# A change to a kernel

A Trainium2 kernel in raw Bass. Each change is traced through the code before it is run; then its result is given, and at the end why.

## The inputs

From the reference program:

~~~python
D_MODEL = 1024
BATCH = 1
SEQ = 512
DEPTH = 2
DEC_BATCH = 1
DEC_SEQ = 32
PAST_LEN = 128
CHUNK = 64
N_EVEN = (DEPTH + 1) // 2
N_ODD = DEPTH // 2
ALPHA = (2 * DEPTH) ** 0.25
BETA = (8 * DEPTH) ** -0.25
LN_EPS = 1e-5
D_MIX = D_MODEL
GLA_HEADS = 4
GLA_DV = D_MIX // 2 // GLA_HEADS
GLA_DK = GLA_DV // 2
GLA_GATE_RANK = 16
GLA_GATE_TAU = 16.0
POOL_GROUPS = 4
POOL_WIDTH = D_MIX // 2
POOL_CH = POOL_WIDTH // POOL_GROUPS
POOL_WINDOWS = (2, 4, 8, 16)
POOL_HIST = 15
D_IN_EVEN = 2 * GLA_HEADS * GLA_DK + 2 * GLA_HEADS * GLA_DV + GLA_GATE_RANK + POOL_WIDTH
MLA_HEADS = 8
MLA_NOPE = 64
MLA_ROPE = 32
MLA_V = 64
MLA_Q_RANK = 256
MLA_KV_RANK = 128
ROPE_THETA = 10000.0
ATTN_Q_BLOCK = 128
MLA_SCALE = (MLA_NOPE + MLA_ROPE) ** -0.5
GMLP_GROUPS = 4
GMLP_WIDTH = D_MIX - MLA_HEADS * MLA_V
GMLP_CH = GMLP_WIDTH // GMLP_GROUPS
GMLP_CHUNK = 128
D_IN_ODD = MLA_Q_RANK + MLA_KV_RANK + MLA_ROPE + 2 * GMLP_WIDTH
N_GROUPS = 4
EXPERTS_PER_GROUP = 8
TOP_K = 2
~~~

The reference program's inputs, by name, type and shape:

~~~text
x_prompt: float32 [1, 512, 1024]
x_sample: float32 [1, 32, 1024]
state_gla: float32 [1, 1, 4, 64, 128]
state_pool: float32 [1, 1, 15, 512]
cache_mla_ckv: float32 [1, 1, 128, 128]
cache_mla_kpe: float32 [1, 1, 128, 32]
w_in_even: float32 [1, 1024, 2064]
w_gate_up: float32 [1, 16, 256]
b_gate: float32 [1, 256]
gla_norm_g: float32 [1, 128]
pool_w: float32 [1, 4, 128, 128]
pool_scale: float32 [1, 512]
w_out_even: float32 [1, 1024, 1024]
w_in_odd: float32 [1, 1024, 1440]
mla_q_norm_g: float32 [1, 256]
mla_w_uq: float32 [1, 256, 768]
mla_kv_norm_g: float32 [1, 128]
mla_w_uk: float32 [1, 128, 512]
mla_w_uv: float32 [1, 128, 512]
gmlp_norm_g: float32 [1, 512]
gmlp_norm_b: float32 [1, 512]
gmlp_ws: float32 [1, 4, 128, 128]
gmlp_bs: float32 [1, 4, 128]
w_out_odd: float32 [1, 1024, 1024]
ln_mix_g: float32 [2, 1024]
ln_mix_b: float32 [2, 1024]
router_group_w: float32 [2, 1024, 4]
router_group_b: float32 [2, 4]
router_expert_w: float32 [2, 1024, 32]
router_expert_b: float32 [2, 32]
expert_w1: float32 [2, 32, 1024, 256]
expert_w3: float32 [2, 32, 1024, 256]
expert_w2: float32 [2, 32, 256, 1024]
ln_ffn_g: float32 [2, 1024]
ln_ffn_b: float32 [2, 1024]
~~~

## The kernel

This version passes the check below. Parts that the changes do not touch are left out, as marked.

~~~python
import concourse.bass as bass
from concourse import mybir
from contextlib import ExitStack
import numpy as np
F32 = mybir.dt.float32
I32 = mybir.dt.int32
U32 = mybir.dt.uint32
ALU = mybir.AluOpType
ACT = mybir.ActivationFunctionType
AX = mybir.AxisListType
P = 128
DM = 1024
KT = DM // P
SEQ, DEC, PAST = 512, 32, 128
TOK = SEQ + DEC
ROWS = [128, 128, 128, 128, 32]
NT = len(ROWS)
# ... lines 18 to 20 left out
NE, DE = 32, 256
NG, EPG = 4, 8
# ... lines 23 to 27 left out
BIG = 1e30
HALF = DM // 2
MH, MN, MR, MV = 8, 64, 32, 64
QW, QR = MN + MR, 256
AW, MW = QR + P + MR, 512
SCALE = float((MN + MR) ** -0.5)
# ... lines 34 to 61 left out
        before = (i[:, None] - P) > (i[None, :] - w)
# ... lines 63 to 76 left out
    at, places = 0, {}
# ... lines 78 to 90 left out
        at, width = self.places[name]
        return self.tile[:, at:at + width]
class Stage(ExitStack):
# ... lines 94 to 96 left out
    def sb(self, name, shape, dt=F32):
        return self.enter_context(self.nc.sbuf_tensor(self.prefix + name, shape, dt))
    def sem(self, name):
        self.sems.append(self.nc.alloc_semaphore(self.prefix + "s_" + name))
        return self.sems[-1]
    def __exit__(self, *exc):
        out = super().__exit__(*exc)
        if exc[0] is None and self.sems:
# ... lines 105 to 109 left out
        self.sem, self.n = sem, 0
# ... lines 111 to 114 left out
class Norm:
    def __init__(self, nc, sb, sem, name):
        self.nc = nc
        self.g, self.b = sb(name + "_g", [P, DM]), sb(name + "_b", [P, DM])
        self.st, self.mv = sb(name + "_st", [P, 2, 12]), sb(name + "_mv", [P, 2, 2])
        self.ve, self.rstd = (sb(name + s, [P, 2]) for s in ("_ve", "_rstd"))
        self.var, self.root, self.centred, self.scaled, self.done = (sem(name + s) for s in ("_var", "_root", "_centred", "_scaled", "_done"))
        self.chain = Chain(sem(name + "_dve"))
# ... lines 123 to 128 stand in the diff
        self.link(dve, ins)
# ... lines 130 to 141 stand in the diff
        A.activation(self.rstd[0:n, i:i + 1], self.ve[0:n, i:i + 1], ACT.Sqrt).then_inc(self.root, 1)
    def pool(self, pool, t, n, src, dst):
        G, i = self.nc.gpsimd, t % 2
        if t < NT - 1:
            pool.wait_ge(self.root, t + 1)
            pool.wait_ge(self.centred, t + 1)
            G.tensor_scalar(src[0:n, :], src[0:n, :], self.rstd[0:n, i:i + 1], None, ALU.mult).then_inc(self.scaled, 1)
            pool.wait_ge(self.scaled, t + 1)
            G.tensor_tensor(dst[0:n, :], src[0:n, :], self.b[0:n, :], ALU.add).then_inc(self.done, 1)
class Weights(Stage):
    W13, W2 = KT * 2 * DE, 2 * DM
    def __init__(self, nc, S, layer):
        super().__init__(nc, f"w{layer}_")
        self.S, self.layer, self.more = S, layer, None
# ... lines 156 to 185 left out
        for h, bank in enumerate((lower, upper)):
# ... lines 187 to 198 left out
        ins = V.scalar_tensor_tensor(s[0:n, cols], x_tok[0:n, t, cols], ALPHA, y, ALU.mult, ALU.add)
    return ins
def even_mixer(nc, S, W):
    bank, x_tok, ident = S.bank, S.x_tok, S.ident("ident")
# ... lines 203 to 207 left out
    with Stage(nc, "m0_") as ctx:
        sb, sem = ctx.sb, ctx.sem
# ... lines 210 to 244 left out
        catT = sb("catT", [P, KT, P])
        s = sb("s", [P, DM])
        ln = Norm(nc, sb, sem, "mix")
        x_in, c_in, g_in, small = sem("x_in"), sem("c_in"), sem("g_in"), sem("small")
# ... lines 249 to 252 left out
        p_z, d_la, p_b, d_q, p_s, d_s = sem("p_z"), sem("d_la"), sem("p_b"), sem("d_q"), sem("p_s"), sem("d_s")
        p_k2, a_k2, p_mix, a_mix, p_pool, a_pool = sem("p_k2"), sem("a_k2"), sem("p_mix"), sem("a_mix"), sem("p_pool"), sem("a_pool")
        p_sps, p_oc, d_st, d_o, p_c, a_c = sem("p_sps"), sem("p_oc"), sem("d_st"), sem("d_o"), sem("p_c"), sem("a_c")
        p_y, d_y, a_gate, d_gate, a_exp, d_d, a_sq, d_sq, a_rs = (sem(x) for x in ("p_y", "d_y", "a_gate", "d_gate", "a_exp", "d_d", "a_sq", "d_sq", "a_rs"))
# ... lines 257 to 261 left out
        D = S.d
        @block.sync
        def _(sp):
            sp.dma_start(x_tok[:, 0:2, :], D["x_prompt"][0, 0:256, :].rearrange("(t p) d -> p t d", p=P)).then_inc(x_in, 16)
            sp.dma_start(S.ident.tile[:], S.ident.source).then_inc(c_in, 16)
            sp.dma_start(x_tok[:, 2:4, :], D["x_prompt"][0, 256:512, :].rearrange("(t p) d -> p t d", p=P)).then_inc(x_in, 16)
            sp.dma_start(x_tok[0:DEC, 4, :], D["x_sample"][0]).then_inc(x_in, 16)
# ... lines 269 to 275 left out
            for t, dst in ((3, S.o["gla_state_prompt"]), (4, S.o["gla_state_sample"])):
                sp.wait_ge(d_st, CDONE[t + 1])
                src = state if t == 3 else state_s
                for h in range(2):
                    sp.dma_start(dst[0, 0].rearrange("(m h) k v -> h k m v", h=2)[h], src[64 * h:64 * h + 64, :, h, :]).then_inc(S.out_done, 16)
            for t in range(NT):
                sp.wait_ge(ln.done, t + 1)
                n = ROWS[t]
                sp.dma_start(S.x_rows.rearrange("(t h) c -> t (h c)", h=2)[t * P:t * P + n, :], x_tok[0:n, t, :]).then_inc(st_out, 16)
            sp.wait_ge(st_out, 16 * NT)
        @block.scalar
        def _(act):
# ... lines 288 to 290 left out
            act.dma_start(C.tile[:], C.source).then_inc(small, 16)
            act.dma_start(wgu[0:GR, :], D["w_gate_up"][0]).then_inc(small, 16)
            act.dma_start(wgu[GR:GR + 1, :], D["b_gate"][0:1, :]).then_inc(small, 16)
            act.dma_start(pw[:], D["pool_w"][0].rearrange("g c d -> c g d")).then_inc(small, 16)
            act.dma_start(pscale[:], D["pool_scale"]).then_inc(small, 16)
            act.dma_start(gn[:], D["gla_norm_g"][0:1, :].to_broadcast([P, GV])).then_inc(small, 16)
            act.dma_start(hist[:], D["state_pool"][0, 0]).then_inc(small, 16)
            act.wait_ge(d_zero, 3)
            for h in range(2):
                act.dma_start(state_s[64 * h:64 * h + 64, :, h, :], D["state_gla"][0, 0].rearrange("(m h) k v -> h k m v", h=2)[h]).then_inc(small, 16)
            act.dma_start(ln.g[:], D["ln_mix_g"][0:1, :].to_broadcast([P, DM])).then_inc(small, 16)
            act.dma_start(ln.b[:], D["ln_mix_b"][0:1, :].to_broadcast([P, DM])).then_inc(small, 16)
            for i in range(2 * NT):
# ... lines 304 to 306 left out
                A.activation(xT[:, 4 * h:4 * h + 4, t * P:t * P + n], bank[i % 4][:].rearrange("p (k n) -> p k n", k=4)[:, :, 0:n], ACT.Copy).then_inc(a_xT, 1)
# ... lines 308 to 311 left out
            def evacuate(t, c):
                n = ROWS[t]
                act.wait_ge(p_in, 4 * t + c + 1)
                if t >= 2:
# ... lines 316 to 319 left out
                    elif c == 2:
                        act.wait_ge(d_o, t - 1)
                if c == 3 and t >= 3:
                    act.wait_ge(p_mix, t - 1)
                dst = (qk[0:n, t % 2, :], v[0:n, t % 2, :], r[0:n, t % 2, :], xp[0:n, t % 3, :])[c]
                src = bank[c % 2][0:n, :] if t < 4 else bank[0][DEC * c:DEC * (c + 1), :]
                A.activation(dst, src, ACT.Copy).then_inc(in_sb, 1)
            for c in range(4):
                evacuate(0, c)
            for t, n in enumerate(ROWS):
# ... lines 330 to 337 left out
                A.activation(za[0:n, :], zb[0:n, :], ACT.Ln, bias=1.0).then_inc(a_gate, 1)
# ... lines 339 to 347 left out
                A.activation(e1[:, 3, :, 0:n], bT[:, :, 0:n], ACT.Exp).then_inc(a_exp, 1)
# ... lines 349 to 351 left out
                if t >= 1:
                    act.wait_ge(p_c, t)
                A.activation(er[0:n, :], r[0:n, t % 2, :], ACT.Exp, scale=-1.0).then_inc(a_er, 1)
                act.wait_ge(p_k2, t + 1)
                A.activation(k2t[0:n, :], bank[4][0:n, 0:256], ACT.Copy).then_inc(a_k2, 1)
# ... lines 357 to 359 left out
                A.activation(mixT[:, :, 0:n], bank[6][:].rearrange("p (g n) -> p g n", g=4)[:, :, 0:n], ACT.Copy).then_inc(a_mix, 1)
                act.wait_ge(p_pool, t + 1)
                if t >= 1:
                    act.wait_ge(p_y, t)
# ... lines 364 to 369 left out
                for h in range(GH):
                    if h or t:
                        act.wait_ge(a_sq, GH * t + h)
                    A.activation(sq[0:n, :], bank[7][0:n, h * GV:(h + 1) * GV], ACT.Square, accum_out=ssq[0:n, h:h + 1]).then_inc(a_sq, 1)
                act.wait_ge(d_sq, t + 1)
                A.activation(rs[0:n, :], ssq[0:n, :], ACT.Sqrt).then_inc(a_rs, 1)
                act.wait_ge(p_c, t + 1)
                A.activation(catT[:, 0:4, 0:n], bank[6][:].rearrange("p (g n) -> p g n", g=4)[:, :, 0:n], ACT.Copy).then_inc(a_c, 1)
                ln.scalar(act, t, n)
        @block.vector
        def _(dve):
            V = nc.vector
            def link(ins):
                dve.wait_ge(dch.sem, dch.inc(ins))
# ... lines 384 to 388 left out
            dve.wait_ge(small, 176)
            for t, n in enumerate(ROWS):
# ... lines 391 to 420 left out
                V.tensor_tensor(r[0:n, t % 2, :], r[0:n, t % 2, :], er[0:n, :], ALU.mult).then_inc(d_r, 1)
                dve.wait_ge(p_s, t + 1)
# ... lines 423 to 444 left out
                ins.then_inc(d_o, 1)
                if t >= 1:
                    dve.wait_ge(ln.done, t)
                dve.wait_ge(p_y, t + 1)
                link(residual(V, bank[2], bank[3], t, x_tok, s))
                dve.sem_inc(d_y, 1)
                ln.vector(dve, t, n, s, x_tok[:, t, :])
        @block.gpsimd
        def _(pool):
            G = nc.gpsimd
            pool.wait_ge(small, 176)
            for t, n in enumerate(ROWS):
                pool.wait_ge(d_r, t + 1)
                G.tensor_tensor(r[0:n, t % 2, :].rearrange("p (h v) -> p h v", h=GH), r[0:n, t % 2, :].rearrange("p (h v) -> p h v", h=GH),
                                gn[0:n, :].unsqueeze(1).to_broadcast([n, GH, GV]), ALU.mult).then_inc(g_r, 1)
                if t >= 3:
                    pool.wait_ge(in_sb, 4 * t + 4)
                    dst = S.o["pool_state_prompt"] if t == 3 else S.o["pool_state_sample"]
                    pool.dma_start(dst[0, 0], xp[n - 15:n, t % 3, :]).then_inc(S.out_pool, 16)
                ln.pool(pool, t, n, s, x_tok[:, t, :])
            pool.wait_ge(ln.done, NT)
            pool.wait_ge(S.out_pool, 32)
        @block.tensor
        def _(pe):
            T = nc.tensor
# ... lines 470 to 507 left out
            pe.wait_ge(small, 176)
            for t, n in enumerate(ROWS):
# ... lines 510 to 514 left out
                T.matmul(bank[4][0:n, 0:256], gT[0:GR + 1, t * P:t * P + n], wgu[:], start=True, stop=True).then_inc(p_z, 1)
# ... lines 516 to 529 left out
                if t >= 1:
                    pe.wait_ge(a_c, t)
# ... lines 532 to 534 left out
                mm.then_inc(p_s, 1)
# ... lines 536 to 542 left out
                if t >= 1:
                    pe.wait_ge(d_o, t)
# ... lines 545 to 567 left out
                for c in range(nch):
# ... lines 569 to 572 left out
                    for m in range(2):
                        mm = T.matmul(bank[7][c * 64:c * 64 + w_, m * 256:(m + 1) * 256], q2[:, m, c * 64:c * 64 + w_],
                                      st[:, m, :, :], start=False, stop=(c == nch - 1 and m == 1), skip_group_check=True)
# ... lines 576 to 578 left out
                pe.wait_ge(d_o, t + 1)
                pe.wait_ge(a_pool, t + 1)
                for m in range(4):
                    mm = T.transpose(bank[6][:, m * P:m * P + n], co[0:n, m * P:(m + 1) * P], ident[0:n, 0:n])
                mm.then_inc(p_c, 1)
                pe.wait_ge(a_c, t + 1)
                pe.wait_ge(wo_in, 16)
                if t >= 1:
                    pe.wait_ge(d_y, t)
                mm = out_products(T, bank[2], bank[3], t, catT, wo)
                mm.then_inc(p_y, 1)
def odd_mixer(nc, S, W):
    bank, x_tok, ident, D = S.bank, S.x_tok, S.ident("ident"), S.d
    KEYS = SEQ + PAST + DEC
    FIRST, FW = [0, AW, AW + MW], [AW, MW, MW]
# ... lines 594 to 601 stand in the diff
            w = [S.shared[:, KT * FIRST[c]:KT * (FIRST[c] + FW[c])].rearrange("p (k n) -> p k n", k=KT) for c in range(3)]
            at = KT * (FIRST[2] + FW[2])
            xT = S.shared[:, at:at + KT * TOK].rearrange("p (k n) -> p k n", k=KT)
            w_in = [wc.sem(f"w_in{c}") for c in range(3)]
            def load_w(sp):
                win = D["w_in_odd"][0].rearrange("(k p) n -> p k n", p=P)
                for c in range(3):
                    sp.dma_start(w[c], win[:, :, FIRST[c]:FIRST[c] + FW[c]]).then_inc(w_in[c], 16)
            combine(nc, S, 0, (xT, load_w))
# ... lines 611 to 613 left out
            wuq = pb("wuq", [P, 2, MH * QW])
            wuk = pb("wuk", [P, MH * MN])
            wuv = pb("wuv", [P, MH * MV])
# ... lines 617 to 629 left out
            kst = pb("kst", [P, NT + 1, QW])
            rt = pb("rt", [P, 4, MR // 2])
            cqT = pb("cqT", [P, 2, P])
            ckvT = pb("ckvT", [P, KEYS])
            qr = pb("qr", [P, MH, QW])
            qt = pb("qt", [P, 4, MH, MR // 2])
            gv = pb("gv", [P, 2, MW])
            vst = pb("vst", [P, 6])
# ... lines 638 to 644 stand in the diff
            p_small, a_cqT, p_uq, a_q, d_rope, p_qT, a_qT = (sem(x) for x in ("p_small", "a_cqT", "p_uq", "a_q", "d_rope", "p_qT", "a_qT"))
            d_kpe, d_vv, a_vrs, d_vs, g_vn, p_gate, d_gated = (sem(x) for x in ("d_kpe", "d_vv", "a_vrs", "d_vs", "g_vn", "p_gate", "d_gated"))
            p_k, a_k, p_val, d_val, d_zero = sem("p_k"), sem("a_k"), sem("p_val"), sem("d_val"), sem("d_zero")
            dch, ach, gch = Chain(sem("d_chain")), Chain(sem("a_chain")), Chain(sem("g_chain"))
            block = pc.enter_context(nc.Block(no_gpsimd_drain=True))
            @block.sync
            def _(sp):
                for t, n in enumerate(ROWS):
# ... lines 653 to 657 left out
                    sp.dma_start(part(S.o["mla_kpe_" + which]), kst[0:n, t, MN:QW]).then_inc(S.out_done, 16)
                sp.wait_ge(g_vn, NT)
                sp.dma_start(S.o["gmlp_v_sample"][0, 0], gv[0:DEC, (NT - 1) % 2, :]).then_inc(S.out_done, 16)
                sp.wait_ge(S.out_done, S.OUT_ODD)
            @block.scalar
            def _(act):
# ... lines 664 to 670 left out
                act.dma_start(kst[:, NT, MN:QW], D["cache_mla_kpe"][0, 0]).then_inc(cache_in, 16)
                for dst, src in ((qg, D["mla_q_norm_g"][0:1, :].to_broadcast([P, QR])), (kg, D["mla_kv_norm_g"][0:1, :].to_broadcast([P, P])),
# ... lines 673 to 675 left out
                    act.dma_start(dst[:], src).then_inc(small, 16)
                def evacuate(t, c):
                    n, i = ROWS[t], 3 * t + c
                    act.wait_ge(p_in, i + 1)
                    src = bank[i % 2][0:n, 0:FW[c]] if t < 4 else bank[0][DEC * c:DEC * (c + 1), 0:FW[c]]
                    if c == 0:
# ... lines 682 to 684 left out
                        A.activation(lat[0:n, t % 2, :], src, ACT.Copy).then_inc(in_sb, 1)
                    elif c == 1:
                        A.activation(u[0:n, t, :], src, ACT.Gelu_apprx_tanh).then_inc(in_sb, 1)
                    else:
                        if t >= 2:
                            act.wait_ge(p_gate, t - 1)
                        A.activation(gv[0:n, t % 2, :], src, ACT.Gelu_apprx_tanh).then_inc(in_sb, 1)
                def mean_squares(t):
# ... lines 693 to 699 left out
                    A.activation(sq[0:n, 0:P], lat[0:n, t % 2, QR:QR + P], ACT.Square, accum_out=ss[0:n, t % 2, 1:2]).then_inc(a_ss, 1)
# ... lines 701 to 709 left out
                for t, n in enumerate(ROWS):
# ... lines 711 to 717 left out
                    A.activation(cqT[:, :, 0:n], bank[3][:, 0:256].rearrange("p (k n) -> p k n", k=2)[:, :, 0:n], ACT.Copy)
                    A.activation(ckvT[:, KPOS[t]:KPOS[t] + n], bank[3][:, 256:256 + n], ACT.Copy).then_inc(a_cqT, 1)
                    if nxt:
                        evacuate(t + 1, 1)
                    act.wait_ge(p_uq, t + 1)
                    if t >= 1:
                        act.wait_ge(p_qT, t)
                    for h in range(2):
                        ins = A.activation(qr[0:n, 4 * h:4 * h + 4, :].rearrange("p h d -> p (h d)"), bank[4 + h][0:n, 0:4 * QW], ACT.Copy)
                    ins.then_inc(a_q, 1)
                    if nxt:
                        evacuate(t + 1, 2)
# ... lines 730 to 736 stand in the diff
                    keys = slice(0, SEQ) if part == 0 else slice(SEQ, KEYS)
                    width = keys.stop - keys.start
                    act.wait_ge(p_k, i + 1)
                    A.activation(kT[0:MN, 2 * pair, keys], bank[i % 4][0:MN, 0:width], ACT.Copy)
                    A.activation(kT[0:MN, 2 * pair + 1, keys], bank[i % 4][MN:P, 0:width], ACT.Copy).then_inc(a_k, 1)
            @block.vector
            def _(dve):
                V = nc.vector
                def link(ins):
                    dve.wait_ge(dch.sem, dch.inc(ins))
# ... lines 747 to 754 left out
                dve.wait_ge(small, 128)
                def rotated_keys(slot, rows):
                    at = KPOS[slot] if slot < NT else SEQ
                    return V.tensor_copy(kT[MN:QW, :, at:at + rows], bank[3][MN:QW, 384:384 + rows].unsqueeze(1).to_broadcast([MR, MH, rows]))
                def statistics(t):
                    n = ROWS[t]
                    dve.wait_ge(a_ss, t + 1)
                    V.tensor_scalar(ss[0:n, t % 2, 0:1], ss[0:n, t % 2, 0:1], 1.0 / QR, EPS, ALU.mult, ALU.add)
                    link(V.tensor_scalar(ss[0:n, t % 2, 1:2], ss[0:n, t % 2, 1:2], 1.0 / P, EPS, ALU.mult, ALU.add))
                    V.reciprocal(ss[0:n, t % 2, :], ss[0:n, t % 2, :]).then_inc(d_ss, 1)
                    dve.wait_ge(in_sb, 3 * t + 3)
                    link(V.bn_stats(vst[0:n, :], gv[0:n, t % 2, :]))
                    link(V.bn_aggr(vmv[0:n, :], vst[0:n, :]))
                    link(V.tensor_scalar(vve[0:n, :], vmv[0:n, 1:2], EPS, None, ALU.add))
                    V.reciprocal(vve[0:n, :], vve[0:n, :]).then_inc(d_vv, 1)
# ... lines 770 to 777 left out
                for t, n in enumerate(ROWS):
# ... lines 779 to 785 left out
                    V.scalar_tensor_tensor(ckvn[0:n, t, :], lat[0:n, i, QR:QR + P], rs[0:n, i, 1:2], kg[0:n, :], ALU.mult, ALU.mult).then_inc(d_n, 1)
                    at = QR + P
                    rotate((kst[0:n, t, MN:MN + R2], kst[0:n, t, MN + R2:QW]), lat[0:n, i, at:at + R2], lat[0:n, i, at + R2:AW],
                           [rt[0:n, k, :] for k in range(4)], cos, sin).then_inc(d_kpe, 1)
                    dve.wait_ge(a_vrs, t + 1)
                    V.tensor_scalar(gv[0:n, i, :], gv[0:n, i, :], vmv[0:n, 0:1], vrs[0:n, :], ALU.subtract, ALU.mult).then_inc(d_vs, 1)
# ... lines 792 to 794 left out
                    lo, hi = qr[0:n, :, MN:MN + R2], qr[0:n, :, MN + R2:QW]
                    rotate((lo, hi), lo, hi, [qt[0:n, k, :, :] for k in range(4)], cos.unsqueeze(1).to_broadcast([n, MH, R2]),
                           sin.unsqueeze(1).to_broadcast([n, MH, R2])).then_inc(d_rope, 1)
                    dve.wait_ge(p_gate, t + 1)
                    for g in range(4):
                        gs = slice(g * P, (g + 1) * P)
                        ins = V.scalar_tensor_tensor(u[0:n, t, gs], bank[2][0:n, gs], bs[0:n, g:g + 1], u[0:n, t, gs], ALU.add, ALU.mult)
                    ins.then_inc(d_gated, 1)
                dve.wait_ge(p_small, NT + 1)
                V.tensor_copy(ckvT[:, SEQ:SEQ + PAST], bank[3][:, 256:384]).then_inc(d_val, 1)
                rotated_keys(NT, PAST).then_inc(d_val, 1)
                for i, (slot, rows) in enumerate([(t, P) for t in range(4)] + [(4, PAST), (5, DEC)]):
                    dve.wait_ge(p_val, i + 1)
                    V.tensor_copy(val[0:rows, slot, :], bank[4 + i % 4][0:rows, :]).then_inc(d_val, 1)
# ... lines 809 to 820 stand in the diff
                T = nc.tensor
                def project(t, c):
                    n, i = ROWS[t], 3 * t + c
                    if t == 0:
                        pe.wait_ge(w_in[c], 16)
                    if t == 4 and c > 0:
                        return
                    if i >= 2:
                        pe.wait_ge(in_sb, i - 1)
                    if t == 4:
                        for k in range(KT):
                            for g in range(3):
                                mm = T.matmul(bank[0][DEC * g:DEC * (g + 1), 0:FW[g]], xT[:, k, t * P:t * P + n], w[g][:, k, :], start=(k == 0), stop=(k == KT - 1))
                        mm.then_inc(p_in, 3)
                        return
                    for k in range(KT):
                        mm = T.matmul(bank[i % 2][0:n, 0:FW[c]], xT[:, k, t * P:t * P + n], w[c][:, k, :], start=(k == 0), stop=(k == KT - 1))
                    mm.then_inc(p_in, 1)
                def small_transposes(slot, rows, latents):
                    if latents:
                        for k in range(2):
                            T.transpose(bank[3][:, k * P:k * P + rows], cqn[0:rows, slot % 2, k * P:(k + 1) * P], ident[0:rows, 0:rows])
                    T.transpose(bank[3][:, 256:256 + rows], ckvn[0:rows, slot, :], ident[0:rows, 0:rows])
                    T.transpose(bank[3][0:QW, 384:384 + rows], kst[0:rows, slot, :], ident[0:rows, 0:rows]).then_inc(p_small, 1)
# ... lines 845 to 850 left out
                pe.wait_ge(small, 128)
                for t, n in enumerate(ROWS):
# ... lines 853 to 882 left out
                    for h in range(MH):
                        mm = T.transpose(bank[6 + h // 4][0:QW, (h % 4) * P:(h % 4) * P + n], qr[0:n, h, :], ident[0:n, 0:n])
# ... lines 885 to 890 left out
                for i in range(8):
                    pair, part = i // 2, i % 2
                    keys = slice(0, SEQ) if part == 0 else slice(SEQ, KEYS)
# ... lines 894 to 897 left out
                    if i == 2:
                        pe.wait_ge(d_gated, NT)
                    T.matmul(bank[i % 4][:, 0:keys.stop - keys.start], wuk[:, pair * P:(pair + 1) * P], ckvT[:, keys], start=True, stop=True).then_inc(p_k, 1)
                pe.wait_ge(a_qT, NT)
                for i, (at, rows) in enumerate([(0, P), (128, P), (256, P), (384, P), (SEQ, PAST), (SEQ + PAST, DEC)]):
                    if i >= 4:
                        pe.wait_ge(d_val, NT + 2 + i - 3)
                    T.matmul(bank[4 + i % 4][0:rows, :], ckvT[:, at:at + rows], wuv[:], start=True, stop=True).then_inc(p_val, 1)
# ... lines 906 to 928 stand in the diff
                sp.dma_start(wo[:], D["w_out_odd"][0].rearrange("(k p) n -> p k n", p=P)).then_inc(wo_in, 16)
                sp.dma_start(ln.g[:], D["ln_mix_g"][1:2, :].to_broadcast([P, DM])).then_inc(ln_in, 16)
                sp.dma_start(ln.b[:], D["ln_mix_b"][1:2, :].to_broadcast([P, DM])).then_inc(ln_in, 16)
                W.load_first(sp, range(2))
                for t, n in enumerate(ROWS):
# ... lines 934 to 942 stand in the diff
                def scores(i):
                    t, h = items[i]
                    n, first = ROWS[t], KB[t][0][1]
                    if i >= 3:
                        pe.wait_ge(a_p, i - 2)
                    T.matmul(bank[i % 3][0:n, 0:WIDTH[t]], qT[:, h, t * P:t * P + n], kT[:, h, first:first + WIDTH[t]], start=True, stop=True).then_inc(p_s, 1)
# ... lines 949 to 1019 stand in the diff
                def link(ins):
# ... lines 1021 to 1053 stand in the diff
                    if t >= 1:
# ... lines 1055 to 1079 stand in the diff
    layer, place, turn = W.layer, W.place, W.turn
    L = f"l{layer}_"
    with Stage(nc, L) as ctx:
        sb = ctx.sb
        W.more = sb("more", [P, len(EXTRA) * (W.W13 + W.W2)])
        meta = sb("meta", [1, 64], I32)
        gidx = sb("gidx", [P, MAXB + 2], I32)
        sidx = sb("sidx", [P, MAXB + 2], I32)
        with Stage(nc, L) as rc:
            rb, rs = rc.sb, rc.sem
            C = Constants(nc, rc, S, "route", L + "const")
            xT = S.shared[:, 2 * (W.W13 + W.W2):2 * (W.W13 + W.W2) + KT * TOK].rearrange("p (k n) -> p k n", k=KT)
            wr = rb("r_w", [P, KT, NG + NE])
            bias = rb("r_b", [P, NG + NE])
            lT = rb("r_lT", [NG + NE, TOK])
# ... lines 1095 to 1121 left out
            free = xT.rearrange("p k n -> p (k n)")
            widths = [2 * NT * P, 2 * NT * MAXB, 2 * NT * MAXB]
            ohp, ohb, val = (free[:, sum(widths[:i]):sum(widths[:i + 1])].rearrange("p (i n) -> p i n", i=2 * NT) for i in range(3))
# ... lines 1125 to 1143 left out
            def _(sp):
# ... lines 1145 to 1147 left out
                sp.dma_start(bias[:, 0:NG], S.d["router_group_b"][layer:layer + 1, :].to_broadcast([P, NG])).then_inc(w_in, 16)
                sp.dma_start(bias[:, NG:], S.d["router_expert_b"][layer:layer + 1, :].to_broadcast([P, NE])).then_inc(w_in, 16)
# ... lines 1150 to 1187 left out
            def _(act):
                for i in range(2 * NT):
# ... lines 1190 to 1192 left out
                    nc.scalar.activation(xT[:, 4 * h:4 * h + 4, t * P:t * P + n],
                                         bank[i % 4][:].rearrange("p (k n) -> p k n", k=4)[:, :, 0:n], ACT.Copy).then_inc(a_xT, 1)
                act.wait_ge(a_ready, 1)
                nc.scalar.activation(ge[:], ge[:], ACT.Exp).then_inc(p_lg, 1)
                nc.scalar.activation(ed[:], dv[:], ACT.Exp).then_inc(p_lg, 1)
            @block.vector
            def _(dve):
                V = nc.vector
                def link(ins):
                    dve.wait_ge(dch.sem, dch.inc(ins))
                for h in range(2):
                    dve.wait_ge(p_log, h + 1)
                    V.tensor_copy(lT[:, h * (TOK // 2):(h + 1) * (TOK // 2)], bank[4 + h][0:36, 0:TOK // 2]).then_inc(d_lT, 1)
# ... lines 1206 to 1259 left out
                V.tensor_copy(nblkb[:], nblk[:].to_broadcast([NE, P])).then_inc(d_ready, 1)
# ... lines 1261 to 1281 left out
                V.tensor_tensor(val, ohb, C("assignment").unsqueeze(2).to_broadcast([P, 2 * NT, MAXB]), ALU.mult).then_inc(d_ready, 1)
# ... lines 1283 to 1301 left out
        with Stage(nc, L) as ec:
# ... lines 1303 to 1320 left out
            def _(sp):
# ... lines 1322 to 1331 left out
                def next_load(b, j, done):
                    sp.wait_ge(h_ps, done)
                    e = sp.value_load(meta[0:1, bass.ds(b + j, 1)], min_val=0, max_val=NE - 1)
                    W.load13(sp, e, j)
                    sp.wait_ge(y_ps, done)
# ... lines 1337 to 1392 left out
            def _(pe):
# ... lines 1394 to 1399 left out
                def up_products(b, j):
                    m = b + j
                    at, loads = (place[m], 32 * turn[m]) if isinstance(b, int) and b < PEELED else (j, b * 16 + 32 - 32 * W.short)
                    pe.wait_ge(W.in13[at], loads)
# ... lines 1404 to 1416 left out
                def down_products(b, j):
                    at, loads = (place[b + j], 16 * turn[b + j]) if isinstance(b, int) and b < PEELED else (j, b * 8 + 16 - 16 * W.short)
                    pe.wait_ge(W.in2[at], loads)
# ... lines 1420 to 1429 left out
                def pair(b):
# ... lines 1431 to 1452 left out
            def _(act):
                tail = act.value_load(meta[0:1, MAXB:MAXB + 1], min_val=NE - 4, max_val=MAXB - 4)
                def x_copy(b, j):
                    act.wait_ge(xT_ps, b + j + 3)
                    nc.scalar.activation(xTs[:, j, :, :].rearrange("p k n -> p (k n)"), bank[j][:], ACT.Copy).then_inc(xT_sb, 1)
                def hidden(b, j):
                    m = b + j
                    act.wait_ge(h_ps, m + 1)
                    nc.scalar.activation(up[:, j, :], bank[2 + j][SLOTS:P, :], ACT.Copy).then_inc(h_up, 1)
# ... lines 1462 to 1473 left out
            def _(dve):
# ... lines 1475 to 1479 left out
                def hidden(b, j):
                    m = b + j
                    dve.wait_ge(h_up, m + 1)
                    nc.vector.tensor_tensor(hsum[:, j, :], bank[2 + j][0:SLOTS, :], up[:, j, :], ALU.add).then_inc(h_sum, 1)
                    dve.wait_ge(h_sil, m + 1)
                    nc.vector.tensor_tensor(hid[:, j, :], sil[:, j, :], hsum[:, j, DE:2 * DE], ALU.mult).then_inc(hid_sb, 1)
# ... lines 1486 to 1493 left out
                def pair(b, first=False):
# ... lines 1495 to 1509 left out
def combine(nc, S, layer, turned=None):
    bank, x_tok, ident, gates = S.bank, S.x_tok, S.ident("ident"), S.gates
    with Stage(nc, f"c{layer}_") as cc:
# ... lines 1513 to 1515 left out
        ln = Norm(nc, cb, cs, "ffn")
# ... lines 1517 to 1520 left out
        def _(sp):
            for t, n in enumerate(ROWS):
# ... lines 1523 to 1525 left out
                if t == 0:
                    sp.dma_start(ln.g[:], S.d["ln_ffn_g"][layer:layer + 1, :].to_broadcast([P, DM])).then_inc(ln_w, 16)
                    sp.dma_start(ln.b[:], S.d["ln_ffn_b"][layer:layer + 1, :].to_broadcast([P, DM])).then_inc(ln_w, 16)
            if turned:
                turned[1](sp)
            if layer == DEPTH - 1:
                for t, n in enumerate(ROWS):
                    sp.wait_ge(ln.done, t + 1)
                    dst = S.o["y_prompt"][0, t * P:t * P + n, :] if t < 4 else S.o["y_sample"][0, :, :]
                    sp.dma_start(dst, x_tok[0:n, t, :]).then_inc(S.out_done, 16)
        @block.scalar
        def _(act):
            A = nc.scalar
            def weigh(t):
                n = ROWS[t]
                act.wait_ge(y_in[t % 3], 16 * (t // 3 + 1))
                if t >= 2:
                    act.wait_ge(ln.done, t - 1)
                A.activation(s[0:n, t % 2, :], yin[0:n, t % 3, 0, :], ACT.Copy, scale=gates[0:n, t, 0:1]).then_inc(first, 1)
            def turn(t):
                n = ROWS[t]
                for h in range(2):
                    act.wait_ge(p_xT, 2 * t + h + 1)
                    A.activation(turned[0][:, 4 * h:4 * h + 4, t * P:t * P + n],
                                 bank[(2 * t + h) % 4][:].rearrange("p (k n) -> p k n", k=4)[:, :, 0:n], ACT.Copy).then_inc(a_xT, 1)
# ... lines 1551 to 1561 left out
        def _(dve):
            V = nc.vector
            for t, n in enumerate(ROWS):
                src = s[0:n, t % 2, :]
# ... lines 1566 to 1592 left out
def stream_step(nc, d, o, places):
    with ExitStack() as ctx:
        S = State()
        S.d, S.o, S.places = d, o, places
        S.x_tok = ctx.enter_context(nc.sbuf_tensor("x_tok", [P, NT, DM], F32))
        S.ident = Constants(nc, ctx, S, "all", "ident")
        S.bank = [ctx.enter_context(nc.psum_tensor(f"bank{i}", [P, 512], F32)) for i in range(8)]
        S.shared = ctx.enter_context(nc.sbuf_tensor("shared", [P, max(4 * KT * 512, 2 * (Weights.W13 + Weights.W2) + KT * TOK)], F32))
        S.gates = ctx.enter_context(nc.sbuf_tensor("gates", [P, NT, 2], F32))
        S.out_done = ctx.enter_context(nc.semaphore("out_done"))
        S.out_pool = ctx.enter_context(nc.semaphore("out_pool"))
        S.x_rows = nc.dram_tensor("x_rows", [2 * TOK, HALF], F32, kind="Internal").ap()
        S.y_rows = nc.dram_tensor("y_rows", [4 * TOK, HALF], F32, kind="Internal").ap()
        S.y_pairs = S.y_rows.rearrange("(t k h) c -> t k (h c)", k=2, h=2)
        S.OUT_ODD = 16 * (4 + 2 * NT + 1)
# ... lines 1608 to 1647 left out
~~~

## The check

Each version is built for the chip and then run in the instruction-level simulator with its race detector on. The run must end, and the outputs must be finite and agree with the reference within bounds. A version can fail by a data race, a semaphore race, a deadlock, NaN or inf, wrong values, a read of memory that it has not written, or a refusal by the build. The simulator fills memory that was never written with NaN and refuses most reads of bytes that still belong to an earlier tile. The race detector takes semaphore waits and drains, with what follows from them, as order. Queue order serves between TensorE's matmuls and transposes, except in the row-tile case below; on another engine it does not order a compute instruction's write after an earlier compute instruction's read, whatever the distance. It also counts as data races, when nothing orders them, two engines on one PSUM bank and 32-partition quadrant, reads included; two matmuls from different row tiles of one tiling mode into one bank and quadrant; and two Pool instructions in which different Q7 cores both read or both write the same 16 partitions, the cores being counted from each operand's start partition. A wait on an engine's compute instruction covers its earlier compute instructions. Most reads of SBUF or PSUM bytes last written under another tensor's name are refused, padding included.

## Change 1, to the kernel above

~~~diff
--- before.py
+++ after.py
@@ -123,6 +123,12 @@
     def link(self, dve, ins):
         dve.wait_ge(self.chain.sem, self.chain.inc(ins))
     def vector(self, dve, t, n, src, dst):
+        self.statistics(dve, t, n, src)
+        self.centre(dve, t, n, src)
+        if t == NT - 1:
+            dve.wait_ge(self.done, t)
+            self.finish(dve, t, n, src, dst)
+    def statistics(self, dve, t, n, src):
         V, i = self.nc.vector, t % 2
         for h in range(2):
             ins = V.bn_stats(self.st[0:n, i, 6 * h:6 * h + 6], src[0:n, h * HALF:(h + 1) * HALF])
@@ -130,12 +136,14 @@
         self.link(dve, V.bn_aggr(self.mv[0:n, i, :], self.st[0:n, i, :]))
         self.link(dve, V.tensor_scalar(self.ve[0:n, i:i + 1], self.mv[0:n, i, 1:2], EPS, None, ALU.add))
         V.reciprocal(self.ve[0:n, i:i + 1], self.ve[0:n, i:i + 1]).then_inc(self.var, 1)
+    def centre(self, dve, t, n, src):
+        V, i = self.nc.vector, t % 2
         V.scalar_tensor_tensor(src[0:n, :], src[0:n, :], self.mv[0:n, i, 0:1], self.g[0:n, :], ALU.subtract, ALU.mult).then_inc(self.centred, 1)
-        if t == NT - 1:
-            dve.wait_ge(self.root, t + 1)
-            dve.wait_ge(self.centred, t + 1)
-            dve.wait_ge(self.done, t)
-            V.scalar_tensor_tensor(dst[0:n, :], src[0:n, :], self.rstd[0:n, i:i + 1], self.b[0:n, :], ALU.mult, ALU.add).then_inc(self.done, 1)
+    def finish(self, dve, t, n, src, dst):
+        V, i = self.nc.vector, t % 2
+        dve.wait_ge(self.root, t + 1)
+        dve.wait_ge(self.centred, t + 1)
+        V.scalar_tensor_tensor(dst[0:n, :], src[0:n, :], self.rstd[0:n, i:i + 1], self.b[0:n, :], ALU.mult, ALU.add).then_inc(self.done, 1)
     def scalar(self, act, t, n):
         A, i = self.nc.scalar, t % 2
         act.wait_ge(self.var, t + 1)
@@ -594,8 +602,8 @@
     KPOS = [0, 128, 256, 384, SEQ + PAST]
     with Stage(nc, "m1_") as ctx:
         sb = ctx.sb
-        qT = sb("qT", [QW, MH, TOK])
-        kT = sb("kT", [QW, MH, KEYS])
+        qT = sb("qT", [P, MH, TOK])
+        kT = sb("kT", [P, MH, KEYS])
         val = sb("val", [P, NT + 1, MH * MV])
         u = sb("u", [P, NT, MW])
         with Stage(nc, "m1w_") as wc, ExitStack() as inner:
@@ -638,7 +646,7 @@
             vmv = pb("vmv", [P, 2])
             vve = pb("vve", [P, 1])
             vrs = pb("vrs", [P, 1])
-            small = sem("small")
+            small, g_zero = sem("small"), sem("g_zero")
             cache_in, ws_in = sem("cache_in"), sem("ws_in")
             p_in, in_sb = sem("p_in"), sem("in_sb")
             p_ws, d_ws, a_ss, d_ss, a_rs, d_n = sem("p_ws"), sem("d_ws"), sem("a_ss"), sem("d_ss"), sem("a_rs"), sem("d_n")
@@ -730,7 +738,7 @@
                         mean_squares(t + 1)
                     act.wait_ge(p_qT, t + 1)
                     for h in range(2):
-                        ins = A.activation(qT[:, 4 * h:4 * h + 4, t * P:t * P + n], bank[6 + h][0:QW, :].rearrange("p (h n) -> p h n", h=4)[:, :, 0:n], ACT.Copy)
+                        ins = A.activation(qT[0:QW, 4 * h:4 * h + 4, t * P:t * P + n], bank[6 + h][0:QW, :].rearrange("p (h n) -> p h n", h=4)[:, :, 0:n], ACT.Copy)
                     ins.then_inc(a_qT, 1)
                 for i in range(8):
                     pair, part = i // 2, i % 2
@@ -809,12 +817,15 @@
             @block.gpsimd
             def _(pool):
                 G = nc.gpsimd
+                G.memset(qT[QW:P, :, :], 0.0).then_inc(g_zero, 1)
+                G.memset(kT[QW:P, :, :], 0.0).then_inc(g_zero, 1)
                 pool.wait_ge(small, 128)
                 for t, n in enumerate(ROWS):
                     i = t % 2
                     pool.wait_ge(d_vs, t + 1)
                     pool.wait_ge(gch.sem, gch.inc(G.tensor_tensor(gv[0:n, i, :], gv[0:n, i, :], vg[0:n, :], ALU.mult)))
                     G.tensor_tensor(gv[0:n, i, :], gv[0:n, i, :], vb[0:n, :], ALU.add).then_inc(g_vn, 1)
+                pool.wait_ge(g_zero, 2)
                 pool.wait_ge(g_vn, NT)
             @block.tensor
             def _(pe):
@@ -906,23 +917,28 @@
         with Stage(nc, "m1a_") as ac:
             ab, sem = ac.sb, ac.sem
             wo = ab("wo", [P, KT, DM])
-            pr = ab("pr", [P, 2, SEQ])
-            pT = ab("pT", [P, 2, 4, P])
-            mx = ab("mx", [P, 2])
-            nb = ab("nb", [P, 2])
-            den = ab("den", [P, 2, MH])
-            ao = ab("ao", [P, MH, MV])
-            catT = ab("catT", [P, KT, P])
-            s = ab("s", [P, DM])
+            pr = ab("pr", [P, 3, SEQ])
+            pT = ab("pT", [P, 4, 4, P])
+            mx = ab("mx", [P, 3])
+            nb = ab("nb", [P, 3])
+            den = ab("den", [P, 3])
+            diag = ab("diag", [P, 3, P])
+            free = S.shared[:, 2 * (W.W13 + W.W2):]
+            catT, s = free[:, 0:KT * P].rearrange("p (k n) -> p k n", k=KT), free[:, KT * P:KT * P + DM]
             ln = Norm(nc, ab, sem, "mix")
             wo_in, ln_in, st_out = sem("wo_in"), sem("ln_in"), sem("st_out")
-            p_s, d_mx, d_nb, a_p, p_pT, d_pT, p_o, d_o, p_c, a_c, p_y, d_y = (
-                sem(x) for x in ("p_s", "d_mx", "d_nb", "a_p", "p_pT", "d_pT", "p_o", "d_o", "p_c", "a_c", "p_y", "d_y"))
+            p_s, d_nb, a_p, d_den, g_diag, p_pT, d_pT, p_o, a_o, p_c, a_c, p_y, d_y = (
+                sem(x) for x in ("p_s", "d_nb", "a_p", "d_den", "g_diag", "p_pT", "d_pT", "p_o", "a_o", "p_c", "a_c", "p_y", "d_y"))
             dch = Chain(sem("d_chain"))
             items = [(t, h) for t in range(NT) for h in range(MH)]
             KB = [[(k, k * P, P) for k in range(t + 1)] for t in range(4)] + [[(4, SEQ, PAST), (5, SEQ + PAST, DEC)]]
             WIDTH = [sum(r for _, _, r in b) for b in KB]
             OUT_AT = 2
+            LN_AT = OUT_AT + 2
+            N_ITEMS = len(items)
+            def tile_before(i, head):
+                t, h = items[i]
+                return t - 1 if t >= 1 and h == head else None
             block = ac.enter_context(nc.Block(no_gpsimd_drain=True))
             @block.sync
             def _(sp):
@@ -934,9 +950,6 @@
                     sp.wait_ge(ln.done, t + 1)
                     sp.dma_start(S.x_rows.rearrange("(t h) c -> t (h c)", h=2)[t * P:t * P + n, :], x_tok[0:n, t, :]).then_inc(st_out, 16)
                 sp.wait_ge(st_out, 16 * NT)
-            def out_after(i):
-                t, h = items[i]
-                return t - 1 if t >= 1 and h == OUT_AT else None
             @block.tensor
             def _(pe):
                 T = nc.tensor
@@ -949,71 +962,80 @@
                 def turn(i):
                     t, h = items[i]
                     n = ROWS[t]
-                    pe.wait_ge(a_p, i + 1)
+                    pe.wait_ge(g_diag, i + 1)
                     if i >= 2:
                         pe.wait_ge(d_pT, i - 1)
                     for b, (_, at, rows) in enumerate(KB[t]):
-                        mm = T.transpose(bank[3 + i % 2][0:rows, b * P:b * P + n], pr[0:n, i % 2, b * P:b * P + rows], ident[0:n, 0:n])
+                        mm = T.matmul(bank[3 + i % 2][0:rows, b * P:b * P + n], pr[0:n, i % 3, b * P:b * P + rows], diag[0:n, i % 3, 0:n],
+                                      start=(b == 0), stop=(b == len(KB[t]) - 1), skip_group_check=True)
                     mm.then_inc(p_pT, 1)
-                def weigh(i):
-                    t, h = items[i]
+                def weigh(pair):
+                    t, h = items[2 * pair]
                     n = ROWS[t]
-                    pe.wait_ge(d_pT, i + 1)
+                    pe.wait_ge(d_pT, 2 * pair + 2)
                     if h == 0 and t >= 1:
-                        pe.wait_ge(d_o, t)
+                        pe.wait_ge(a_o, t)
                     for b, (slot, _, rows) in enumerate(KB[t]):
-                        mm = T.matmul(bank[5][0:n, h * MV:(h + 1) * MV], pT[0:rows, i % 2, b, 0:n], val[0:rows, slot, h * MV:(h + 1) * MV],
-                                      start=(h == 0 and b == 0), stop=(h == MH - 1 and b == len(KB[t]) - 1), skip_group_check=True)
+                        for e in range(2):
+                            mm = T.matmul(bank[5][MV * e:MV * (e + 1), h // 2 * P:h // 2 * P + n], val[0:rows, slot, (h + e) * MV:(h + e + 1) * MV],
+                                          pT[0:rows, (2 * pair + e) % 4, b, 0:n], start=(h == 0 and b == 0), stop=(h == MH - 2 and b == len(KB[t]) - 1),
+                                          skip_group_check=True)
                     mm.then_inc(p_o, 1)
                 def output(t):
                     n = ROWS[t]
-                    pe.wait_ge(d_o, t + 1)
                     if t >= 1:
                         pe.wait_ge(d_y, t)
                     else:
                         pe.wait_ge(wo_in, 16)
-                    for k in range(KT):
-                        src = ao[0:n, 2 * k:2 * k + 2, :].rearrange("p h d -> p (h d)") if k < 4 else u[0:n, t, (k - 4) * P:(k - 3) * P]
-                        mm = T.transpose(bank[6 + k // 4][:, (k % 4) * P:(k % 4) * P + n], src, ident[0:n, 0:n])
+                    for k in range(4):
+                        mm = T.transpose(bank[6][:, k * P:k * P + n], u[0:n, t, k * P:(k + 1) * P], ident[0:n, 0:n])
                     mm.then_inc(p_c, 1)
+                    pe.wait_ge(a_o, t + 1)
                     pe.wait_ge(a_c, t + 1)
                     mm = out_products(T, bank[6], bank[7], t, catT, wo)
                     mm.then_inc(p_y, 1)
                 scores(0)
-                for i in range(len(items)):
-                    if i + 1 < len(items):
-                        scores(i + 1)
-                    if i >= 1:
-                        weigh(i - 1)
+                scores(1)
+                for i in range(N_ITEMS):
+                    if i + 2 < N_ITEMS:
+                        scores(i + 2)
+                    if i >= 2 and i % 2 == 0:
+                        weigh(i // 2 - 1)
                     turn(i)
-                    if out_after(i) is not None:
-                        output(out_after(i))
-                weigh(len(items) - 1)
+                    if tile_before(i, OUT_AT) is not None:
+                        output(tile_before(i, OUT_AT))
+                weigh(N_ITEMS // 2 - 1)
                 output(NT - 1)
             @block.scalar
             def _(act):
                 A = nc.scalar
-                def output(t):
+                def heads(t):
+                    act.wait_ge(p_o, MH // 2 * (t + 1))
+                    if t >= 1:
+                        act.wait_ge(p_y, t)
+                    n = ROWS[t]
+                    A.activation(catT[:, 0:4, 0:n], bank[5][:].rearrange("p (k n) -> p k n", k=4)[:, :, 0:n], ACT.Copy).then_inc(a_o, 1)
+                def gated(t):
                     n = ROWS[t]
                     act.wait_ge(p_c, t + 1)
-                    if t >= 1:
-                        act.wait_ge(p_y, t)
-                    for h in range(2):
-                        ins = A.activation(catT[:, 4 * h:4 * h + 4, 0:n], bank[6 + h][:].rearrange("p (k n) -> p k n", k=4)[:, :, 0:n], ACT.Copy)
-                    ins.then_inc(a_c, 1)
-                    ln.scalar(act, t, n)
+                    A.activation(catT[:, 4:8, 0:n], bank[6][:].rearrange("p (k n) -> p k n", k=4)[:, :, 0:n], ACT.Copy).then_inc(a_c, 1)
                 for i, (t, h) in enumerate(items):
                     n = ROWS[t]
                     act.wait_ge(d_nb, i + 1)
-                    if i >= 2:
-                        act.wait_ge(p_pT, i - 1)
-                    if h == 0 and t >= 2:
-                        act.wait_ge(d_o, t - 1)
-                    A.activation(pr[0:n, i % 2, 0:WIDTH[t]], bank[i % 3][0:n, 0:WIDTH[t]], ACT.Exp, bias=nb[0:n, i % 2:i % 2 + 1], scale=SCALE,
-                                 accum_out=den[0:n, t % 2, h:h + 1]).then_inc(a_p, 1)
-                    if out_after(i) is not None:
-                        output(out_after(i))
-                output(NT - 1)
+                    if i >= 3:
+                        act.wait_ge(p_pT, i - 2)
+                        act.wait_ge(d_den, i - 2)
+                    A.activation(pr[0:n, i % 3, 0:WIDTH[t]], bank[i % 3][0:n, 0:WIDTH[t]], ACT.Exp, bias=nb[0:n, i % 3:i % 3 + 1], scale=SCALE,
+                                 accum_out=den[0:n, i % 3:i % 3 + 1]).then_inc(a_p, 1)
+                    if tile_before(i, 1) is not None:
+                        heads(t - 1)
+                    if tile_before(i, OUT_AT) is not None:
+                        gated(t - 1)
+                    if tile_before(i, LN_AT + 1) is not None:
+                        ln.scalar(act, t - 1, ROWS[t - 1])
+                heads(NT - 1)
+                gated(NT - 1)
+                ln.scalar(act, NT - 1, DEC)
             @block.vector
             def _(dve):
                 V = nc.vector
@@ -1021,33 +1043,29 @@
                     dve.wait_ge(dch.sem, dch.inc(ins))
                 def maximum(i):
                     t, h = items[i]
-                    n, j = ROWS[t], i % 2
+                    n, j = ROWS[t], i % 3
                     dve.wait_ge(p_s, i + 1)
                     if t < 4:
-                        link(V.memset(bank[i % 3][0:64, WIDTH[t] - 64:WIDTH[t]], -BIG))
-                    if i >= 2:
-                        dve.wait_ge(a_p, i - 1)
-                    link(V.reduce_max(mx[0:n, j:j + 1], bank[i % 3][0:n, 0:WIDTH[t]], AX.X))
+                        link(V.memset(bank[j][0:64, WIDTH[t] - 64:WIDTH[t]], -BIG))
+                    if i >= 3:
+                        dve.wait_ge(a_p, i - 2)
+                    link(V.reduce_max(mx[0:n, j:j + 1], bank[j][0:n, 0:WIDTH[t]], AX.X))
                     V.tensor_scalar(nb[0:n, j:j + 1], mx[0:n, j:j + 1], -SCALE, None, ALU.mult).then_inc(d_nb, 1)
+                def denominator(i):
+                    n, j = ROWS[items[i][0]], i % 3
+                    dve.wait_ge(a_p, i + 1)
+                    V.reciprocal(den[0:n, j:j + 1], den[0:n, j:j + 1]).then_inc(d_den, 1)
                 def turned(i):
                     t, h = items[i]
                     n = ROWS[t]
                     dve.wait_ge(p_pT, i + 1)
-                    if i >= 2:
-                        dve.wait_ge(p_o, i - 1)
+                    if i >= 4:
+                        dve.wait_ge(p_o, i // 2 - 1)
                     if t < 4:
-                        V.tensor_copy(pT[:, i % 2, 0:t + 1, 0:n], bank[3 + i % 2][:].rearrange("p (b n) -> p b n", b=4)[:, 0:t + 1, 0:n]).then_inc(d_pT, 1)
+                        V.tensor_copy(pT[:, i % 4, 0:t + 1, 0:n], bank[3 + i % 2][:].rearrange("p (b n) -> p b n", b=4)[:, 0:t + 1, 0:n]).then_inc(d_pT, 1)
                     else:
-                        V.tensor_copy(pT[:, i % 2, 0, 0:n], bank[3 + i % 2][:, 0:n])
-                        V.tensor_copy(pT[0:DEC, i % 2, 1, 0:n], bank[3 + i % 2][0:DEC, P:P + n]).then_inc(d_pT, 1)
-                def heads(t):
-                    n = ROWS[t]
-                    dve.wait_ge(p_o, MH * (t + 1))
-                    if t >= 1:
-                        dve.wait_ge(p_c, t)
-                    link(V.reciprocal(den[0:n, t % 2, :], den[0:n, t % 2, :]))
-                    V.tensor_tensor(ao[0:n, :, :], bank[5][0:n, :].rearrange("p (h d) -> p h d", h=MH),
-                                    den[0:n, t % 2, :].unsqueeze(2).to_broadcast([n, MH, MV]), ALU.mult).then_inc(d_o, 1)
+                        V.tensor_copy(pT[:, i % 4, 0, 0:n], bank[3 + i % 2][:, 0:n])
+                        V.tensor_copy(pT[0:DEC, i % 4, 1, 0:n], bank[3 + i % 2][0:DEC, P:P + n]).then_inc(d_pT, 1)
                 def output(t):
                     n = ROWS[t]
                     dve.wait_ge(p_y, t + 1)
@@ -1055,25 +1073,36 @@
                         dve.wait_ge(ln.done, t)
                     link(residual(V, bank[6], bank[7], t, x_tok, s))
                     dve.sem_inc(d_y, 1)
-                    ln.vector(dve, t, n, s, x_tok[:, t, :])
                 dve.wait_ge(ln_in, 32)
                 maximum(0)
-                for i in range(len(items)):
+                maximum(1)
+                denominator(0)
+                for i in range(N_ITEMS):
                     t, h = items[i]
-                    if i + 1 < len(items):
-                        maximum(i + 1)
-                    if h == 1 and t >= 1:
-                        heads(t - 1)
+                    if tile_before(i, OUT_AT + 1) is not None:
+                        output(t - 1)
+                    if i + 2 < N_ITEMS:
+                        maximum(i + 2)
                     turned(i)
-                    if out_after(i) is not None:
-                        output(out_after(i))
-                heads(NT - 1)
+                    if i + 1 < N_ITEMS:
+                        denominator(i + 1)
+                    if tile_before(i, LN_AT) is not None:
+                        ln.statistics(dve, t - 1, ROWS[t - 1], s)
+                    if tile_before(i, LN_AT + 1) is not None:
+                        ln.centre(dve, t - 1, ROWS[t - 1], s)
+                    if tile_before(i, LN_AT + 3) is not None:
+                        ln.finish(dve, t - 1, ROWS[t - 1], s, x_tok[:, t - 1, :])
                 output(NT - 1)
+                ln.vector(dve, NT - 1, DEC, s, x_tok[:, NT - 1, :])
             @block.gpsimd
             def _(pool):
                 pool.wait_ge(ln_in, 32)
-                for t, n in enumerate(ROWS):
-                    ln.pool(pool, t, n, s, x_tok[:, t, :])
+                for i, (t, h) in enumerate(items):
+                    n, j = ROWS[t], i % 3
+                    pool.wait_ge(d_den, i + 1)
+                    if i >= 3:
+                        pool.wait_ge(p_pT, i - 2)
+                    nc.gpsimd.tensor_scalar(diag[0:n, j, 0:n], ident[0:n, 0:n], den[0:n, j:j + 1], None, ALU.mult).then_inc(g_diag, 1)
                 pool.wait_ge(ln.done, NT)
 def moe(nc, S, W):
     bank, x_tok, ident, gates = S.bank, S.x_tok, S.ident("ident"), S.gates
~~~

### Trace

1. Hunks in order.
- H1/H2: `Norm.vector` splits into `statistics`, `centre`, `finish`; `done >= t` now precedes the `root` and `centred` waits.
- H3: `qT`, `kT` grow from QW=96 to 128 partitions.
- H4: new semaphore `g_zero`.
- H5: the ScalarE copy writes `qT[0:QW]`.
- H6: Pool memsets `qT[96:128]`, `kT[96:128]`, and waits `g_zero >= 2`.
- H7: `pr`, `mx`, `nb`, `den` get 3 slots, `pT` 4; new `diag`; `ao` goes; `catT`, `s` become views of `S.shared`; new `d_den`, `g_diag`, `a_o`; LN_AT=4.
- H8: `out_after` goes.
- H9: PE `turn` becomes a matmul with `diag`; `weigh` works on head pairs, transposed into bank 5; `output` transposes only `u`; scores run two ahead. ScalarE gets `heads`, `gated`, and a later `ln.scalar`. DVE gets 3 slots and `denominator`.
- H10: `turned` uses 4 slots; DVE `heads` goes.
- H11: DVE loop reordered, layer norm finished on DVE; Pool builds `diag`.

2. H1/H2. For the other users the instructions are the same, with three waits permuted before the one `finish` instruction at t=4. Closed.

3. H3/H5/H6. An SBUF tensor reserves its bytes on all 128 partitions, so there is no growth. The memsets touch partitions 96–127; other writers touch `kT[0:MN]`, `kT[MN:QW]`, `qT[0:QW]`, which are disjoint. The memsets write different tensors from the same start partition 96, so core numbering agrees. The next Pool instruction touches `gv`, other bytes. `pool.wait_ge(g_zero, 2)` sits before the block end, so `scores` reading 128 partitions finds zeros written under the names `qT`, `kT`. The zero rows add nothing to the product.

4. Space. Per partition: `pr` +2048 B, `pT` +4096, `diag` +1536, `ao` −2048, `catT` −4096, `s` −4096. The net is a shrink. `shared` holds at least `2*(W13+W2) + KT*TOK` elements, so `free` has at least 4352; `catT` and `s` need 2048. `W.load_first(sp, range(2))` is left out; the router places its own `xT` at the same offset `2*(W13+W2)`, which marks where the two weight slots end. The views keep the name `shared`, and each is written before it is read.

5. Score banks. `scores(i)` waits `a_p >= i-2`: Exp(i−3) has read `bank[i%3]`, and Exp(i−3) followed `d_nb`, hence DVE's reads. `maximum(i)` waits `p_s >= i+1`, and `a_p >= i-2` before rewriting `nb` slot i%3. Is `mx` rewritten after its reader? Exp(i−3) waited on `d_nb` from that very `tensor_scalar`. Closed.

6. `den`, `pr`, `diag`. Exp(i) writes `pr` and `den` slot i%3 after `p_pT >= i-2` and `d_den >= i-2`. Does Pool's read of `den` for i−3 precede it? `turn(i-3)` waited `g_diag >= i-2`, and `p_pT >= i-2` follows that matmul, so the order is transitive. Pool rewrites `diag` slot j after `p_pT >= i-2`. `turn(i)` dropped `a_p`, but `g_diag(i)` follows `d_den(i)`, which follows `a_p >= i+1`. All Pool operands start at partition 0, so cores agree between consecutive instructions.

7. `turn` values. The output is pr_blockᵀ·diag(1/den), the normalised transpose. Only b=0 has `start`. The Trainium skill, "PSUM — Partial Sum Buffer", states that this clears the written-bits over the bank on the quadrants written, and later matmuls on disjoint columns overwrite. b=0 has 128 rows for every t (PAST=128 at t=4), so b=1 with 32 rows at columns 128..159 finds clear bits. The bank 3+i%2 rewrite waits `d_pT >= i-1`. Every matmul starts its operands at partition 0, so one row tile is used.

8. `weigh`. Pair p waits `d_pT >= 2p+2`, both heads. At h=0,b=0, e=0 clears quadrants 0–1 and e=1 clears quadrants 2–3 of bank 5; neither clears the other's bits. Pairs h=2,4,6 write columns 128, 256, 384 onward with clear bits, then accumulate over b. Partition 64e+d of chunk h//2 is feature (h+e)·64+d, matching the old `ao[2k:2k+2]` layout. `turned(i)` overwrites slot i%4, read by pair i//2−2; `p_o >= i//2-1` counts exactly that pair (i=4,5 need 1; i=39 needs 18).

9. Bank 5 and `catT`. `heads(t)` waits `p_o >= 4(t+1)`; the next tile's first pair waits `a_o >= t`. `catT[:,0:4]` is rewritten after `p_y >= t`. `gated(t)` waits `p_c >= t+1`, whose transposes follow `out_products(t-1)` in PE order. Bank 6 transposes wait `d_y >= t`; `out_products` waits `a_c`, after ScalarE left bank 6, and bank 7's reader is covered by `d_y`.

10. Deadlock, around a tile edge (tile 1 starts at i=8). PE order: iteration 8 holds scores(10), weigh(3), turn(8); iteration 10 holds scores(12), weigh(4), turn(10), output(0). ScalarE order: Exp(9), heads(0), Exp(10), gated(0), Exp(11).
- heads(0) needs weigh(3): scores(10) needs Exp(7), weigh(3) needs turned(7). Met.
- weigh(4) needs `a_o >= 1` from heads(0). Met.
- gated(0) blocks ScalarE until `p_c`. Before it PE needs scores(12) (Exp(9)), turned(9), and turn(10), which needs `d_den(10)`. DVE iteration 9 runs maximum(11), turned(9), denominator(10), needing scores(11), turn(9), Exp(10), all earlier. Met.
- DVE iteration 10: maximum(12), turned(10), denominator(11) needs Exp(11), after gated(0). Met, since PE did not depend on it.
- DVE output(0) at iteration 11 needs `p_y`, from `a_o` and `a_c`. Met. Exp(12), Exp(13) need maximum(12), maximum(13), issued in iterations 10 and 11.
- statistics at i=12; ScalarE `ln.scalar` after Exp(13) waits `var`; DVE iteration 12 needs only Exp(13) before it. `finish` at i=15 needs `root`, already issuable.
The tail: weigh(19), heads(4), gated(4), output(4) need `p_o=20`, `d_y >= 4` (given at i=35), `a_o=5`. All are reached.

11. Layer norm on `s`. Does `centre` overwrite `s` before `bn_stats` has read it? The `link` after the last `bn_stats` covers both halves, and `bn_aggr`'s `mv` is linked. `finish` waits `root` and `centred`. The next residual waits `ln.done >= t`. `ve`/`rstd` slot reuse at t+2 follows `done(t+1)`, which follows `finish(t)` and Sqrt(t). `finish` writes `x_tok[t]` after the linked residual read. `done` is now incremented only by DVE, in tile order, five times; SP and Pool waits (1..5) are reached. Removing `ln.pool` removes its waits with the instructions they guarded; `scaled` goes unused.

12. Weighing. No unordered access, cycle or unwritten read was found in the printed lines; `out_products` and `load_first` are unseen. The riskiest new access is Exp(i) rewriting `den` slot i%3 after Pool's read, closed by `act.wait_ge(p_pT, i - 2)` through `pe.wait_ge(g_diag, i + 1)`. The version is expected to pass.

Verdict before the run: it passes the check (chance of passing: 77 in 100).

### Result

The version failed with a data race.

~~~text
RaceCondition: Serialization hazard (Pool instruction with Q7 core 0 writing SBUF partitions 96-111 then Pool instruction with Q7 core 6 writing SBUF partitions 96-111): the earlier instruction is Pool instruction #160 and engine Pool is only synchronized with Pool instructions through #158 when the current instruction issues; two Q7 cores both reading, or both writing, the same 16 SBUF partitions at the same time can corrupt data and hang the Pool engine (seen on trn2 hardware). Make the Pool engine wait for the earlier instruction's completion before it issues the current one.
Earlier instruction:
I-3464 :  PL Memset out=[dt.float32@m1_kT_set+516096:[[5376, 32], [1, 5376]]] mode=Const constant=0  update:S[m1p_s_g_zero]++1
Current instruction:
I-3467 :  PL TensorTensor wait:S[m1p_s_d_vs]>=1 out=[dt.float32@m1p_gv_set:[[1024, 128], [1, 512]]] in=[dt.float32@m1p_gv_set:[[1024, 128], [1, 512]], dt.float32@m1p_vg_set:[[512, 128], [1, 512]]] op=AluOpType.mult  update:S[m1p_s_g_chain]++1
~~~

## Trying a fix

The earlier line is `G.memset(kT[QW:P, :, :], 0.0)`: its offset 516096 is 96·5376, so it starts at partition 96 and Q7 core 0 writes 96-111. The current line is the first `gv` multiply, on 128 partitions from 0, whose core 6 writes 96-111. Step 3 dismissed this pair as touching other bytes, but the hazard goes by partitions and cores, not addresses. The change added the memsets and put `pool.wait_ge(g_zero, 2)` after the loop; `small` and `d_vs` do not count them, so Pool is synchronized only through #158. A repair can make Pool wait for both memsets before its first `gv` instruction, as the message asks. Moving the existing wait directly behind them does so and still protects the block's end. The printed `diag` instructions all start at partition 0.

~~~diff
--- before.py
+++ after.py
@@ -820,4 +820,5 @@
                 G.memset(qT[QW:P, :, :], 0.0).then_inc(g_zero, 1)
                 G.memset(kT[QW:P, :, :], 0.0).then_inc(g_zero, 1)
+                pool.wait_ge(g_zero, 2)
                 pool.wait_ge(small, 128)
                 for t, n in enumerate(ROWS):
@@ -826,5 +827,4 @@
                     pool.wait_ge(gch.sem, gch.inc(G.tensor_tensor(gv[0:n, i, :], gv[0:n, i, :], vg[0:n, :], ALU.mult)))
                     G.tensor_tensor(gv[0:n, i, :], gv[0:n, i, :], vb[0:n, :], ALU.add).then_inc(g_vn, 1)
-                pool.wait_ge(g_zero, 2)
                 pool.wait_ge(g_vn, NT)
             @block.tensor
~~~

The count 2 covers both memsets, so the `gv` multiply issues only after cores 0 and 1 have left partitions 96-127. The two memsets share their start partition and need no wait between them. No deadlock arises, since the memsets wait for no other engine; space is unchanged. What remains is a fault that this one hid in the attention stage, where left-out helpers such as `out_products` and `load_first` cannot be checked; the printed waits there close. Chance of passing: 85 in 100.

The patched version passed the check.

The pass confirms that the order was missing between the memsets and the first `gv` multiply, and that nothing behind it fails this check. It shows nothing of a chip, where the patched version was not run. The patch cures the fault by moving one wait; it gives up only the freedom of the memsets to overlap that multiply.

## Why change 1 failed

The rule comes from the check and the message: Q7 cores are counted from each operand's start partition, and different cores must not both read, or both write, the same 16 partitions unordered. Before the change this block had no Pool instruction ahead of the `gv` loop. The Trainium skill, "GPSIMD Engine Reference", states that consecutive Pool instructions are no barrier between cores; the message reports corruption and hangs seen on trn2, so harm there is possible.

The trace in hindsight. Step 3 went wrong. It applied the core rule to the two memsets ("same start partition 96, so core numbering agrees"), then left it for the next neighbour and asked only whether the bytes differ. The start of `kT[QW:P]` and the 128 rows of `gv[0:n]` were both printed. The step noted that `pool.wait_ge(g_zero, 2)` "sits before the block end" but tested it only for `scores`, not for the loop it followed.

Step 12's finding of no unordered access is therefore false. Step 1 lists DVE's three slots and `denominator` under H9, but they stand in H10, a slip that does not bear on the failure. In the recount the six sizes listed in step 4 sum to −2560 B, and step 8's 18 for i=39 holds. The pass of the patched version raised nothing in the simulator against the deciding steps 5 to 11.

To carry over. When a change adds or moves a Pool compute instruction, or a wait between two of them, count the cores from each operand's start partition for it and for the Pool instructions not ordered with it, whatever tensors they touch. Where different cores both read or both write the same 16 partitions, check that Pool waits for the earlier instruction's completion before it issues the later one; a wait behind the later one comes too late.
